# A change to a kernel

A Trainium2 kernel in raw Bass. Each change is traced through the code before it is run; then its result is given, and at the end why.

## The inputs

From the reference program:

~~~python
D_MODEL = 1024
BATCH = 1
SEQ = 256
DEPTH = 2
CHUNK = 64
Q_BLOCK = 128
MLA_HEADS = 8
MLA_NOPE = 64
MLA_ROPE = 32
MLA_V = 64
MLA_Q_RANK = 256
MLA_KV_RANK = 128
ROPE_THETA = 10000.0
CONV_GROUPS = 4
CONV_GROUP_WIDTH = 64
CONV_CH = CONV_GROUPS * CONV_GROUP_WIDTH
CONV_WIDTH = 3
SB_HEADS = 4
SB_HEAD_DIM = 64
SB_WIDTH = SB_HEADS * SB_HEAD_DIM
D_MIX = MLA_HEADS * MLA_V + CONV_CH + SB_WIDTH
IN_SIZES = (MLA_Q_RANK, MLA_KV_RANK, MLA_ROPE,
            CONV_CH, CONV_CH, CONV_CH,
            SB_WIDTH, SB_WIDTH, SB_WIDTH)
IN_COLS = sum(IN_SIZES)
IN_SPLITS = tuple(int(v) for v in np.cumsum(IN_SIZES)[:-1])
PEER_HEADS = 8
PEER_N_KEYS = 128
PEER_N_EXPERTS = PEER_N_KEYS * PEER_N_KEYS
PEER_D_KEY = 256
PEER_HALF = PEER_D_KEY // 2
PEER_TOPK = 16
PEER_TOKEN_BLOCK = 128
LN_EPS = 1e-5
RMS_EPS = 1e-6
DEEPNORM_ALPHA = (2.0 * DEPTH) ** 0.25
DEEPNORM_BETA = (8.0 * DEPTH) ** -0.25
NEG_INF = -1e30
GRID_W = 64
CTX_LEN = 256
HEAD_DIM = 64
N_Q_HEADS = 8
def setup_inputs(seed=0):
    out = dict(first_inputs(seed))
    for name, value in second_inputs(seed + 1).items():
        if name != "x":
            out[name + "_2"] = value
    return out
def setup_inputs(seed=0):
    import zlib
    import numpy as np
    out = dict(_drawn_inputs(seed))
    spreads = {}
    factors = {'q_norm_g': 8.0,
     'kv_norm_g': 8.0,
     'norm_pre_mix_2': 2.801,
     'norm_post_mix_2': 2.749,
     'norm_post_ffn_2': 2.94,
     'sink_2': 64.0}
    for name, (base, spread) in spreads.items():
        noise = np.random.default_rng([zlib.crc32(name.encode()), seed]).standard_normal(out[name].shape)
        drawn = base * np.exp(spread * noise) if base else spread * noise
        out[name] = __import__('jax').numpy.asarray(drawn.astype(out[name].dtype))
    for name, factor in factors.items():
        out[name] = (out[name] * factor).astype(out[name].dtype)
    return out
~~~

## The kernel

This version passes the check below. Parts that the changes do not touch are left out, as marked.

~~~python
import itertools
import math
from contextlib import ExitStack
import numpy as np
import concourse.bass as bass
from concourse import mybir
P = 128
D = 1024
DC = D // P
S = 256
NT = S // P
LAYERS = 2
# ... lines 13 to 32 left out
CONST = {}
# ... lines 34 to 76 left out
def network(nc, d, out):
# ... lines 78 to 80 left out
    with ctx:
        ctx.enter_context(nc.allow_non_contiguous_dma(reason="small vectors and column blocks of weights"))
        def sb(name, shape, dt=f32):
            return ctx.enter_context(nc.sbuf_tensor(name, shape, dt))
        def sem(name):
            return ctx.enter_context(nc.semaphore(name))
        NW, WC = 3, 2048
        WIDE = 36
        NS = 9
        NR = NS - 3
        K_ = sb("consts", [P, NCONST])
        X = sb("X", [P, NT, D])
        XC = sb("XC", [P, NT, D])
        XN = sb("XN", [P, NT, D])
        HT = sb("HT", [P, DC, S])
        HN = sb("HN", [P, D])
        W = sb("W", [P, NW, WC])
        RING = sb("RING", [P, NR, D])
        ACC = sb("ACC", [P, D])
# ... lines 100 to 106 stand in the diff
        MC = sb("MC", [P, 4, MODC])
        KC0 = sb("KC0", [P, 4, S])
        VC0 = sb("VC0", [P, NT, P])
# ... lines 110 to 115 left out
        MV = sb("MV", [P, NT, 2])
# ... lines 117 to 119 left out
        RSD = sb("RSD", [P, NT, 2])
# ... lines 121 to 128 left out
        ACTS = sb("ACTS", [P, PICKS])
        POS = sb("POS", [P, NT], i32)
        WK = sb("WORK", [P, 16384])
        def const(name):
            lo, hi = CONST[name]
            return K_[:, lo:hi]
        ident = const("ident")
# ... lines 136 to 158 left out
        LTT = carve(12800, 3 * S).rearrange("p (c s) -> p c s", c=3)
# ... lines 160 to 188 left out
        LTTB = carve(7716, 3 * P).rearrange("p (c s) -> p c s", c=3)
        QT1B = carve(6916, 1024).rearrange("p (h s) -> p h s", h=H1)
        PQB = carve(5124, 2048).rearrange("p (u s) -> p u s", u=SETS)
        DIAG = carve(5124, 3072).rearrange("p (k n) -> p k n", k=24)
# ... lines 193 to 196 left out
        SLOT = [RING[:, s, :] for s in range(NR)] + [carve(16384 - (NS - s) * D, D) for s in range(NR, NS)]
# ... lines 198 to 206 left out
        for who, nb in (("l", 4), ("c", 2)):
            at = 8704
# ... lines 209 to 221 left out
        filled = sem("filled")
        emptied = {"V": sem("emptied_by_vector"), "A": sem("emptied_by_scalar")}
        w_landed = [sem(f"w_landed{i}") for i in range(2 * NW)]
        w_passed = sem("w_passed")
        v_step, a_step = sem("v_step"), sem("a_step")
# ... lines 227 to 233 stand in the diff
        marks = {}
# ... lines 235 to 250 left out
        def landed(n):
            if n < WIDE:
                return w_landed[place(n)], 16 * (n // (2 * NW) + 1)
# ... lines 254 to 259 stand in the diff
            return marks[kind, p]
        banks, order = {}, []
        by_count = {"V": 0, "A": 0}
        def wait_full(eng, name):
            n = banks[name][0]
            eng.wait_ge(filled, n + 1)
            return BK[n % RB]
        def wait_empty(eng, *names):
            for name in names:
                _, by, count = banks[name]
                eng.wait_ge(emptied[by], count)
# ... lines 271 to 275 left out
        GATES = {("b0", 0): (0, 1), ("b1", 0): (3, 1), ("c0", 1): (0, 2), ("c0", 2): (3, 4), ("l1", 1): (3, 4)}
# ... lines 277 to 287 left out
        def _(pe):
            passed = [0]
            chunks = []
            def open_bank(name, by):
                n = len(order)
                if n >= RB:
                    wait_empty(pe, order[n - RB])
                by_count[by] += 1
                banks[name] = (n, by, by_count[by])
                order.append(name)
                return BK[n % RB]
            def weight(src):
                n = len(chunks)
                k, cols = src.shape[1], src.shape[2]
                at = place(n)
# ... lines 303 to 309 left out
            def last_read(mm, closing):
                if closing:
                    mm.then_inc(filled, 1)
                    chunks[-1]["free"] = (filled, closing)
                else:
                    passed[0] += 1
                    mm.then_inc(w_passed, 1)
# ... lines 317 to 327 stand in the diff
                    mm = pe.transpose(b[0:rows, j * P:(j + 1) * P], a, ident)
                mm.then_inc(filled, 1)
            def cols_of(w_, c0, n, k=DC):
# ... lines 331 to 349 left out
            def ada(p, aw, whos, groups, beside=None):
                nw = len(whos)
                src = aw.rearrange("(k p) n -> p k n", p=P)
                groups = list(groups)
                for kind, q in columns_order(groups):
                    half = groups.index(q) % 2
                    if kind == "mr":
                        at = group_column(q)
# ... lines 358 to 367 left out
                    if q < 8:
                        b = open_bank(("mc", p, q), "A")
                        for j in range(4):
                            mm = pe.matmul(b[:, j * nw:(j + 1) * nw], ROWT[:, half, j * P:(j + 1) * P],
                                           const("who")[:, whos[0]:whos[-1] + 1], start=True, stop=True)
                        mm.then_inc(filled, 1)
                        continue
# ... lines 375 to 381 stand in the diff
                    transposes(("hT", p, i, c2), by[c2 % 2],
# ... lines 383 to 385 left out
            def block1(l):
# ... lines 387 to 390 left out
                def wch(c0, n):
                    return weight(win[:, :, c0:c0 + n])
                w = wch(0, 256)
# ... lines 394 to 400 stand in the diff
                pe.wait_ge(mark("lat", p), 1)
                transposes(("lt", p, 0), "V", [LNQ[:, t, j * P:(j + 1) * P] for j in range(2) for t in range(NT)])
                transposes(("lt", p, 1), "V", [LNQ[:, t, QR:QR + P] for t in range(NT)])
                wait_empty(pe, ("sq", p), ("sk", p))
                for i, (kt, qt) in enumerate(((0, 0), (1, 1), (0, 1))):
# ... lines 406 to 409 left out
                    mm.then_inc(filled, 1)
                w = weight(d["w_uq"][l].rearrange("(k p) n -> p k n", p=P))
                wait_empty(pe, ("lt", p, 0), ("lt", p, 1))
                for t in range(NT):
                    for j, (c0, n) in enumerate(((0, 5 * QK), (5 * QK, 3 * QK))):
# ... lines 415 to 420 left out
                        else:
                            mm.then_inc(filled, 1)
# ... lines 423 to 477 left out
                for t in range(NT):
                    b = open_bank(("mo", p, t), "V")
                    for h in range(H1):
                        for kt in range(t + 1):
                            at = t * 1024 + (h * (t + 1) + kt) * P
                            mm = pe.matmul(b[:, h * VD:(h + 1) * VD], PT1[:, at:at + P], V1[:, kt, h, :],
                                           start=(kt == 0), stop=(kt == t))
                    mm.then_inc(filled, 1)
# ... lines 486 to 491 left out
                for j in range(4):
                    w = weight(wo[:, :, j * 256:(j + 1) * 256])
# ... lines 494 to 500 stand in the diff
                for i in range(4):
# ... lines 502 to 509 left out
                def scores(t, i):
# ... lines 511 to 515 left out
                    mm.then_inc(filled, 1)
# ... lines 517 to 522 left out
            def by_halves(name, by, src, t, tokens, columns):
                b = open_bank(name, by)
                T = slice(t * P, (t + 1) * P)
# ... lines 526 to 539 left out
            def tile1(l, t):
                p, q = f"b{l}", (f"b{l}", t)
                aw = d["ada_w"][l]
                T = slice(t * P, (t + 1) * P)
# ... lines 544 to 549 left out
                win = d["w_in"][l].rearrange("(k p) n -> p k n", p=P)
                by_halves(("in", q, 0), "A", win[:, :, 0:416], t, [(0, 416)], [])
# ... lines 552 to 558 stand in the diff
                for i, (kt, qt) in enumerate(((0, 0),) if t == 0 else ((1, 1), (0, 1))):
                    b = open_bank(("z", q, i), "A")
# ... lines 561 to 563 left out
                    mm.then_inc(filled, 1)
                w = weight(d["w_uq"][l].rearrange("(k p) n -> p k n", p=P))
                wait_empty(pe, ("lt", q))
                for j, (c0, n) in enumerate(((0, 5 * QK), (5 * QK, 3 * QK))):
# ... lines 568 to 572 left out
                    else:
                        mm.then_inc(filled, 1)
# ... lines 575 to 609 left out
                mm.then_inc(filled, 1)
# ... lines 611 to 616 left out
                for h in range(H1):
                    for kt in range(t + 1):
                        at = (h * (t + 1) + kt) * P
                        mm = pe.matmul(b[:, h * VD:(h + 1) * VD], PT1B[:, at:at + P], V1B[:, kt, h, :],
                                       start=(kt == 0), stop=(kt == t))
                mm.then_inc(filled, 1)
# ... lines 623 to 625 left out
                transposes(("cT", q, 1), "A", [XN[:, t, c * P:(c + 1) * P] for c in (4, 5)])
                wait_empty(pe, ("cT", q, 0), ("cT", q, 1))
# ... lines 628 to 634 stand in the diff
                lifted(1)
# ... lines 636 to 641 left out
                def scores(i):
# ... lines 643 to 647 left out
                    mm.then_inc(filled, 1)
# ... lines 649 to 658 left out
                for i, k in enumerate(picks):
                    g = gather(ls, ts, 1, k)
                    pe.wait_ge(rows_in[g % NS], 16 * (g // NS + 1))
                    for hf in range(2):
                        mm = pe.matmul(bs[hf][:, :], DIAG[:, i, :], SLOT[g % NS][:, hf * 512:(hf + 1) * 512],
                                       start=(i == 0), stop=(i == len(picks) - 1))
                        if hf == 0 and i == len(picks) - 1:
                            mm.then_inc(filled, 1)
                    mm.then_inc(slots_passed, 1)
                pe.matmul(bs[1][0:1, 0:1], ident[0:1, 0:1], ident[0:1, 1:2], start=False, stop=True, skip_group_check=True).then_inc(filled, 1)
            def block2(p, l, who, kv_only=False):
                S2, PT2, WB = S2_[who], PT2_[who], WB_[who]
# ... lines 671 to 677 stand in the diff
                at = {"q0": 0, "q1": 256, "kv": 512, "u0": 768, "u1": 1024}
                for i, name in enumerate(todo):
                    w = weight(win[:, :, at[name]:at[name] + 256])
# ... lines 681 to 684 left out
                if not kv_only:
# ... lines 686 to 690 left out
                    for c in range(4):
# ... lines 692 to 695 left out
                        mm.then_inc(filled, 1)
# ... lines 697 to 786 left out
                for j in range(4):
                    w = weight(wo[:, :, j * 256:(j + 1) * 256])
                    if j == 0:
                        wait_empty(pe, ("fo", p, 0), ("fo", p, 1), *[("cT", p, i) for i in range(2) if who == "c"])
# ... lines 791 to 799 stand in the diff
                    bs = []
                    for g, src in enumerate((wg, wu)):
                        w = weight(src[:, :, c * 256:(c + 1) * 256])
                        if c == 0 and g == 0:
                            wait_hT(p, 2)
                        for j in range(2):
# ... lines 806 to 811 left out
                            if g == 1 and j == 0:
                                mm.then_inc(filled, 1)
# ... lines 814 to 817 left out
                for c in range(NF // 2):
                    w = weight(wd[c])
                    for t in range(NT):
                        for hf in range(2):
# ... lines 822 to 825 left out
                            if c == NF // 2 - 1 and (t, hf) != (1, 1):
                                mm.then_inc(filled, 1)
# ... lines 828 to 831 left out
            pe.wait_ge(mark("cact", "all"), 1)
# ... lines 833 to 856 stand in the diff
                    pass
        @block.sync
        def _(sp):
            early = CONST["who"][1]
            sp.dma_start(K_[:, 0:early], d["consts"][:, 0:early]).then_inc(ident_in, 16)
# ... lines 862 to 865 left out
            for e in stream:
                if e is chunks[2 * NW]:
                    sp.dma_start(X[:, :, :], d["x"][0].rearrange("(t p) n -> p t n", p=P)).then_inc(x_loaded, 16)
                if e is chunks[12]:
                    sp.dma_start(K_[:, early:NCONST], d["consts"][:, early:NCONST]).then_inc(consts_in, 16)
                if e is chunks[8 * NW]:
                    sp.dma_start(XC[:, :, :], d["ctx_2"][0].rearrange("(t p) n -> p t n", p=P)).then_inc(ctx_loaded, 16)
                if "dst" in e:
                    n = e["n"]
                    if held_before(n) >= 0:
                        sp.wait_ge(*chunks[held_before(n)]["free"])
                    sp.dma_start(e["dst"], e["src"]).then_inc(landed(n)[0], 16)
                else:
                    if e["after"]:
                        sp.wait_ge(*e["after"])
                    for dst, src in e["pairs"]:
                        sp.dma_start(dst, src).then_inc(e["landed"], 16)
            sp.wait_ge(mark("xu", "l1"), 2 * NT)
            sp.dma_start(out[0].rearrange("(t p) n -> p t n", p=P), X[:, :, :]).then_inc(stored, 16)
            sp.wait_ge(stored, 16)
        @block.gpsimd
        def _(gp):
            gp.wait_ge(mark("cleared", "all"), 1)
            for s, (a, pq, pk, cw) in enumerate((("ada_b", "q_norm_g", "kv_norm_g", "conv_w"),) * 2):
                gp.dma_start(CIN[0:48, s, :], d[a][s].rearrange("(r c) -> r c", c=P)).then_inc(vectors, 16)
                gp.dma_start(CIN[48:50, s, :], d[pq][s].rearrange("(r c) -> r c", c=P)).then_inc(vectors, 16)
                gp.dma_start(CIN[50:51, s, :], d[pk][s].rearrange("(r c) -> r c", c=P)).then_inc(vectors, 16)
                gp.dma_start(CIN[51:57, s, :], d[cw][s].rearrange("w (r c) -> (w r) c", c=P)).then_inc(vectors, 16)
            for s in range(2):
                gp.dma_start(CIN[0:48, 2 + s, :], d["b_ada_2"][s].rearrange("(r c) -> r c", c=P)).then_inc(vectors, 16)
                gp.dma_start(CIN[48:56, 2 + s, :], d["norm_pre_mix_2"][s].rearrange("(r c) -> r c", c=P)).then_inc(vectors, 16)
# ... lines 897 to 902 stand in the diff
            for l in range(LAYERS):
                for t in range(NT):
                    for table in range(2):
                        rows = d[("peer_u", "peer_v")[table]].rearrange("l e n -> (l e) n")
                        for k in range(PICKS):
                            g = gather(l, t, table, k)
                            if table == 0 and k % GP == 0:
                                gp.wait_ge(mark("routed", f"b{l}"), t * GROUPS + k // GP + 1)
                            if g >= NS:
                                gp.wait_ge(*given_back(g - NS))
                            if g < NR:
                                gp.wait_ge(*[e for e in stream if "dst" in e][WIDE - NW + g // 2]["free"])
# ... lines 915 to 917 left out
        def stepper(eng, chain):
            n, last = {}, [None]
            def do(ins, s=chain):
                n[s.name] = n.get(s.name, 0) + 1
                ins.then_inc(s, 1)
                last[0] = (s, n[s.name])
            def settle():
                eng.wait_ge(*last[0])
# ... lines 926 to 929 left out
        def _(act):
            do, settle, n = stepper(act, a_step)
            A = act.activation
            def free(name, ins):
                do(ins, emptied["A"])
                assert n[emptied["A"].name] == banks[name][2] and banks[name][1] == "A", name
            def copy(name, out_, src=None, scale=1.0):
                b = wait_full(act, name)
                free(name, A(out_, b[:, :] if src is None else src(b), ACT.Copy, scale=scale))
# ... lines 939 to 951 left out
            def modulate(p, i, chunks=(1, 3)):
                m, sh = MODS[p], (0 if i == 0 else 16)
                for c2 in chunks:
                    b = wait_full(act, ("hT", p, i, c2))
                    for j in range(2):
                        c = 2 * c2 + j
                        ins = A(HT[:, c, :], b[:, j * S:(j + 1) * S], ACT.Identity,
                                bias=MC[:, m, sh + c:sh + c + 1], scale=MC[:, m, sh + 8 + c:sh + 9 + c])
                        free(("hT", p, i, c2), ins) if j else do(ins)
            def ada(p, whos, groups):
                nw, groups = len(whos), list(groups)
                for kind, q in columns_order(groups):
# ... lines 964 to 968 left out
                             lambda b: b[:, 0:4 * nw].rearrange("p (u n) -> p n u", n=nw))
# ... lines 970 to 976 stand in the diff
                    pass
            def block1(l):
# ... lines 979 to 1014 left out
                for t in range(NT):
                    act.wait_ge(mark("smax", p), t + 1)
                    w = (t + 1) * P
                    for h in range(H1):
                        s_ = S1[:, t * 1024 + h * w:t * 1024 + (h + 1) * w]
                        ins = A(s_, s_, ACT.Exp, bias=MX8[:, t, h:h + 1], accum_out=SUM8[:, t, h:h + 1])
# ... lines 1021 to 1048 left out
            def tile1(l, t):
                p, q = f"b{l}", (f"b{l}", t)
                T = slice(t * P, (t + 1) * P)
                m, steps = MODS[p], 4 * t
                def lifted(i):
                    sh = 16 * i
                    for hf in range(2):
                        b = wait_full(act, ("hT", q, i, hf))
                        for j in range(4):
                            c = 4 * hf + j
                            ins = A(HT[:, c, T], b[:, j * P:(j + 1) * P], ACT.Identity,
                                    bias=MC[:, m, sh + c:sh + c + 1], scale=MC[:, m, sh + 8 + c:sh + 9 + c])
# ... lines 1061 to 1078 left out
                for j in range(3):
                    ins = A(LTTB[:, j, :], b[:, j * P:(j + 1) * P], ACT.Copy, scale=COLV[:, l, 48 + j:49 + j])
# ... lines 1081 to 1107 left out
                for h in range(H1):
                    s_ = S1B[:, h * w:(h + 1) * w]
                    ins = A(s_, s_, ACT.Exp, bias=MX8[:, t, h:h + 1], accum_out=SUM8[:, t, h:h + 1])
# ... lines 1111 to 1134 left out
                for i, k in enumerate(BY_PE[ls, ts]):
                    ins = A(DIAG[:, i, :], ident, ACT.Copy, scale=ACTS[:, k:k + 1])
# ... lines 1137 to 1244 left out
            c0 = block2("c0", 0, "c")
# ... lines 1246 to 1250 left out
            all_of(ada("b0", [0], FIRST))
# ... lines 1252 to 1260 stand in the diff
            gelu(0, 0)
            next(c0)
            all_of(ada("b1", [0], SECOND))
# ... lines 1264 to 1276 left out
            act.wait_ge(mark("xu", "c0"), 2)
# ... lines 1278 to 1284 left out
        def _(ve):
            do, settle, n = stepper(ve, v_step)
            def free(name, ins):
                do(ins, emptied["V"])
                assert n[emptied["V"].name] == banks[name][2] and banks[name][1] == "V", name
# ... lines 1290 to 1299 stand in the diff
                    do(ve.bn_aggr(MV[:, t, :], parts[:, t, :, :]))
                settle()
                do(ve.tensor_tensor(VE[:, :, 0], MV[:, :, 0], MV[:, :, 0], ALU.mult))
# ... lines 1303 to 1322 left out
            def normalise(p, i, src, eps, rms, dst, done):
                stats(p, i, src, eps, rms)
                for t in range(NT):
                    if rms:
                        ins = ve.tensor_scalar(dst[:, t, :], src[:, t, :], RSD[:, t, 0:1], None, ALU.mult)
                    else:
                        ins = ve.tensor_scalar(dst[:, t, :], src[:, t, :], MV[:, t, 0:1], RSD[:, t, 0:1],
# ... lines 1330 to 1332 left out
            def modulate(p, i):
                m, sh = MODS[p], (0 if i == 0 else 16)
                for c2 in (0, 2):
                    b = wait_full(ve, ("hT", p, i, c2))
                    for j in range(2):
                        c = 2 * c2 + j
                        ins = ve.tensor_scalar(HT[:, c, :], b[:, j * S:(j + 1) * S], MC[:, m, sh + 8 + c:sh + 9 + c],
# ... lines 1340 to 1459 left out
            def dots(p, l, t, rounds):
# ... lines 1461 to 1469 left out
            def sums(l, t, rounds):
                k0, nr = rounds
                for k in range(PER * k0, PER * (k0 + nr)):
# ... lines 1473 to 1479 left out
                    if k < 2:
                        ins = ve.tensor_scalar(acc, SLOT[g % NS], ACTS[:, k:k + 1], None, ALU.mult)
                    else:
                        ins = ve.scalar_tensor_tensor(out=acc, in0=SLOT[g % NS], scalar=ACTS[:, k:k + 1], in1=acc,
                                                      op0=ALU.mult, op1=ALU.add)
                    ins.then_inc(slots_free, 1)
            def stage(l, t, table, plan):
                p = f"b{l}"
                if table == 0 and (l or t):
                    do(ve.tensor_copy(HB[:, :], HN[:, :]))
                    settle()
                for k in range(ROUNDS):
                    sums(l, t, (k, 1)) if table else dots(p, l, t, (k, 1))
                    for step in plan.get(k, ()):
                        next(step, None)
                ve.wait_ge(slots_free, vector_done(gather(l, t, table + 1, 0)))
                if table == 0:
                    do(ve.tensor_copy(ACTS[:, 0:1], ACTS[:, 0:1]), mark("dots", p))
                    softmax_weights(p, t)
                    ve.wait_ge(mark("gelu", p), t + 1)
                    do(ve.tensor_tensor(ACTS[:, :], ACTS[:, :], GW[:, t, :], ALU.mult), mark("weighed", p))
                    settle()
                    return
                if (l, t) in SHARED:
                    q = ("b1", SHARED.index((l, t)))
                    for hf in range(2):
                        b = wait_full(ve, ("sum", q, hf))
                        c = slice(hf * 512, (hf + 1) * 512)
                        free(("sum", q, hf), ve.tensor_tensor(ACC[:, c], ACC[:, c], b[:, :], ALU.add))
                    settle()
                do(ve.tensor_tensor(HB[:, :], HB[:, :], ACC[:, :], ALU.add))
                settle()
                do(ve.tensor_tensor(HB[:, :], HB[:, :], GA[:, GATES[p, 0][1], :], ALU.mult))
                settle()
                do(ve.scalar_tensor_tensor(out=X[:, t, :], in0=X[:, t, :], scalar=ALPHA, in1=HB[:, :],
                                           op0=ALU.mult, op1=ALU.add))
                settle()
                moments(p, t)
# ... lines 1518 to 1525 left out
            def inverse(p, t, both=False):
                std_seen[p] += 1
                ve.wait_ge(mark("std", p), std_seen[p])
# ... lines 1529 to 1542 stand in the diff
                do(ve.tensor_scalar(XN[:, t, :], X[:, t, :], MV[:, t, 0:1], RSD[:, t, 0:1], ALU.subtract, ALU.mult),
                   mark("y", p))
            def tile1(l, t):
                p, q = f"b{l}", (f"b{l}", t)
# ... lines 1547 to 1553 stand in the diff
                    do(ve.memset(SKZB, 0.0), mark("zeroed", p))
                    finish_mod(p, p, l, 0, False, 0)
# ... lines 1556 to 1642 left out
                free(("mo", q), ve.tensor_tensor(XN[:, t, 0:512].rearrange("p (h n) -> p h n", h=H1),
                                                 b[:, :].rearrange("p (h n) -> p h n", h=H1),
                                                 RS8[:, t, :].unsqueeze(2).to_broadcast([P, H1, VD]), ALU.mult))
# ... lines 1646 to 1654 stand in the diff
                    c = slice(hf * 512, (hf + 1) * 512)
                    free(("mx", q, hf), ve.tensor_tensor(XN[:, t, c], b[:, :], GA[:, gs[0], c], ALU.mult))
                settle()
                do(ve.scalar_tensor_tensor(out=X[:, t, :], in0=X[:, t, :], scalar=ALPHA, in1=XN[:, t, :], op0=ALU.mult, op1=ALU.add))
# ... lines 1659 to 1665 stand in the diff
                yield
# ... lines 1667 to 1670 left out
            def block1(l):
                p = f"b{l}"
                gs = GATES[p, 0]
                if l == 0:
                    ve.wait_ge(x_loaded, 16)
                normalise(p, 1, X, LN_EPS, False, XN, mark("y", p))
# ... lines 1677 to 1691 stand in the diff
                b = wait_full(ve, ("ch", p))
                free(("ch", p), ve.tensor_tensor(UU[:, :, 2:S + 2], two(b[:, :]), CC, ALU.mult))
# ... lines 1694 to 1729 left out
                for j in range(2):
                    ins = ve.tensor_scalar(LTT[:, j, :], b[:, j * S:(j + 1) * S], COLV[:, l, 48 + j:49 + j], None, ALU.mult)
# ... lines 1732 to 1797 left out
                for t in range(NT):
                    b = wait_full(ve, ("mo", p, t))
                    free(("mo", p, t), ve.tensor_tensor(XN[:, t, 0:512].rearrange("p (h n) -> p h n", h=H1),
                                                        b[:, :].rearrange("p (h n) -> p h n", h=H1),
# ... lines 1802 to 1808 stand in the diff
                    b = wait_full(ve, ("mx", p, j))
                    c = slice(j * 256, (j + 1) * 256)
# ... lines 1811 to 1819 left out
                for _ in route(p, l, 0, 0):
                    pass
# ... lines 1822 to 1828 stand in the diff
                stage(l, 0, 0, every)
                for _ in choices:
# ... lines 1831 to 1863 stand in the diff
                do(ve.reciprocal(RSD[:, :, 0], SD[:, :, 0]))
                settle()
            def rows_over_root(p, i):
                inverse_root(p, i)
                for t in range(NT):
                    ins = ve.tensor_scalar(XN[:, t, :], X[:, t, :], RSD[:, t, 0:1], None, ALU.mult)
                    do(ins, mark("y", p)) if t else do(ins)
                settle()
            def block2(p, l, who, kv_only=False):
# ... lines 1873 to 1875 left out
                if who == "c":
                    for half in range(1 if kv_only else 2):
# ... lines 1878 to 1884 stand in the diff
                    do(ve.memset(WB, 0.0), mark("zero", p))
                if p == "c0":
# ... lines 1887 to 2039 left out
                else:
                    wait_empty(ve, *names)
                    residual(4, gs[1])
                yield
# ... lines 2044 to 2050 stand in the diff
                    for _ in s:
# ... lines 2052 to 2058 stand in the diff
                stage(t, 1 - t, 1, {**{k: [a] for k in (0, 1)}, **{8 + (23 * i) // 20: [a] for i in range(5 * GROUPS)}})
                finish(a)
# ... lines 2061 to 2085 left out
~~~

## The check

Each version is built for the chip and then run in the instruction-level simulator with its race detector on. The run must end, and the outputs must be finite and agree with the reference within bounds. A version can fail by a data race, a semaphore race, a deadlock, NaN or inf, wrong values, a read of memory that it has not written, or a refusal by the build. The simulator fills memory that was never written with NaN and refuses most reads of bytes that still belong to an earlier tile.

## Change 1, to the kernel above

~~~diff
--- before.py
+++ after.py
@@ -100,7 +100,7 @@
         JUNK = ACC[:, :].bitcast(bf16).rearrange("p (e n) -> p e n", e=2)
         GA = sb("GA", [P, 5, D])
         ROWT = sb("ROWT", [P, 2, 512])
-        ROWS = sb("ROWS", [P, 2, D])
+        ROWM = sb("ROWM", [P, D])
         COLV = sb("COLV", [P, 5, P])
         CACT = sb("CACT", [P, DC, 32])
         CR = sb("CR", [P, 3, MODC])
@@ -227,7 +227,7 @@
         ident_in, consts_in, conditions = sem("ident_in"), sem("consts_in"), sem("conditions")
         x_loaded, ctx_loaded = sem("x_loaded"), sem("ctx_loaded")
         vectors = sem("vectors")
-        rows_landed, rows_read = sem("rows_landed"), sem("rows_read")
+        row_vectors, rows_landed, wide_rows = sem("row_vectors"), sem("rows_landed"), sem("wide_rows")
         slots_free, slots_passed = sem("slots_free"), sem("slots_passed")
         rows_in = [sem(f"gathered{i}") for i in range(NS)]
         stored = sem("stored")
@@ -254,6 +254,9 @@
             return w_landed[place(n)], 16 * (WIDE // (2 * NW) + (n - WIDE) // NW + 1)
         def held_before(n):
             return n - 2 * NW if n < WIDE + NW else n - NW
+        ROW_AT = {"ada_1": 0, "ada_2": 2, "ln1_g": 4, "ln1_b": 6, "ln2_g": 8, "ln2_b": 10, "ada2_1": 12, "ada2_2": 14,
+                  "post_mix": 16, "post_ffn": 18}
+        NROWS = 20
         def mark(kind, p):
             if (kind, p) not in marks:
                 marks[kind, p] = sem(f"{kind}_{p}")
@@ -317,11 +320,14 @@
                     chunks[-1]["free"] = (w_passed, passed[0])
             def load(pairs, landed, after=None):
                 stream.append({"pairs": pairs, "landed": landed, "after": after})
-            nrows = [0]
-            def load_rows(a, b):
-                load([(ROWS[:, 0, :], a.partition_broadcast(P)), (ROWS[:, 1, :], b.partition_broadcast(P))],
-                     rows_landed, (rows_read, nrows[0]) if nrows[0] else None)
-                nrows[0] += 1
+            def spread_into(b, kind, l, hf, start):
+                r = ROW_AT[kind] + l
+                return pe.matmul(b[:, :], ident[0:NROWS, r:r + 1].to_broadcast([NROWS, P]), ROWM[0:NROWS, hf * 512:(hf + 1) * 512],
+                                 start=start, stop=True)
+            def spread(name, kind, l):
+                for hf in range(2):
+                    b = open_bank((*name, hf), "V")
+                    spread_into(b, kind, l, hf, True).then_inc(filled, 1)
             def transposes(name, by, parts, rows=P):
                 b = open_bank(name, by)
                 for j, a in enumerate(parts):
@@ -375,7 +381,9 @@
                     for who in (u for u in whos if (p, u) in GATES):
                         b = open_bank(("ga", p, who, (q - 8) // 2, q % 2), "A")
                         pe.matmul(b[:, :], const("who")[:, who:who + 1].to_broadcast([P, P]), ROWT[:, half, :],
-                                  start=True, stop=True).then_inc(filled, 1)
+                                  start=True, stop=False)
+                        spread_into(b, ("ada_" if p[0] == "b" else "ada2_") + "12"[(q - 8) // 2], int(p[1]), q % 2, False)\
+                            .then_inc(filled, 1)
             def modulated(p, i, ny, by="VA"):
                 pe.wait_ge(mark("y", p), ny)
                 for c2 in range(4):
@@ -394,7 +402,6 @@
                 wait_hT(p, 0)
                 by_tokens(("ql", p), "A", w, 256, HT)
                 by_tokens(("kl", p), "A", wch(256, 160), 160, HT)
-                load_rows(d["ada_b"][l][2 * D:3 * D], d["ada_b"][l][5 * D:6 * D])
                 for name, c0, by in (("cb", 416, "A"), ("cc", 672, "A"), ("ch", 928, "V"), ("sq", 1184, "A"), ("sk", 1440, "A")):
                     by_columns((name, p), by, wch(c0, 256), HT)
                 by_tokens(("sv", p), "A", wch(1696, 256), 256, HT)
@@ -494,7 +501,6 @@
                     if j == 0:
                         wait_empty(pe, *[("cT", p, i) for i in range(3)])
                     by_tokens(("mx", p, j), "V", w, 256, HT)
-                load_rows(d["ln1_g"][l], d["ln1_b"][l])
                 ada(p, aw, [0], SECOND)
                 modulated(p, 2, 2)
                 pe.wait_ge(mark("skn", p), 32)
@@ -552,7 +558,6 @@
                 by_halves(("in", q, 1), "A", win[:, :, 416:928], t, [], [0, 128, 256, 384])
                 by_halves(("in", q, 2), "A", win[:, :, 928:1440], t, [], [0, 128, 256, 384])
                 by_halves(("in", q, 3), "A", win[:, :, 1440:1952], t, [(256, 256)], [0, 128])
-                load_rows(d["ada_b"][l][2 * D:3 * D], d["ada_b"][l][5 * D:6 * D])
                 pe.wait_ge(mark("lat", p), t + 1)
                 transposes(("lt", q), "A", [LNQB[:, j * P:(j + 1) * P] for j in range(3)])
                 wait_empty(pe, ("in", q, 3))
@@ -628,7 +633,8 @@
                 pe.wait_ge(mark("conv", p), t + 1)
                 for hf in range(2):
                     by_halves(("mx", q, hf), "V", wo[:, :, hf * 512:(hf + 1) * 512], t, [(0, 512)], [])
-                load_rows(d["ln1_g"][l], d["ln1_b"][l])
+                spread(("ln1", p, t, 0), "ln1_g", l)
+                spread(("ln1", p, t, 1), "ln1_b", l)
                 load([(SKNB[:, :, 0, :], d["peer_k1"][l].rearrange("h n d -> n h d")),
                       (SKNB[:, :, 1, :], d["peer_k2"][l].rearrange("h n d -> n h d"))],
                      mark("skn", p), (filled, len(order)))
@@ -671,7 +677,6 @@
                 V, VA = ("V", "VA") if who == "l" else ("A", "AA")
                 if p == "l1":
                     ada("l1", d["w_ada_2"][1], [1], GATE2)
-                    load_rows(d["b_ada_2"][1][5 * D:6 * D], d["norm_post_ffn_2"][1])
                 modulated(p, 0, 1, VA)
                 win = d["w_in_2"][l].rearrange("(k p) n -> p k n", p=P)
                 todo = ["kv"] if kv_only else ["q0", "q1", "kv", "u0", "u1"]
@@ -791,9 +796,10 @@
                     by_tokens(("mx", p, j), V, w, 256, HT)
                 if p == "l0":
                     ada("l1", d["w_ada_2"][1], [1], GATE1)
-                    load_rows(d["b_ada_2"][1][2 * D:3 * D], d["norm_post_mix_2"][1])
                 yield
                 modulated(p, 2, 2, VA)
+                if who == "l":
+                    spread(("post", "l1", l), ("post_mix", "post_ffn")[l], 1)
                 wg = d["w_gate_2"][l].rearrange("(k p) n -> p k n", p=P)
                 wu = d["w_up_2"][l].rearrange("(k p) n -> p k n", p=P)
                 for c in range(NF // 2):
@@ -833,24 +839,29 @@
             ada("b0", d["ada_w"][0], [0], FIRST)
             pe.wait_ge(vectors, 16 * 17)
             transposes(("col", 0), "A", [CIN[:, s, :] for s in range(4)])
+            pe.wait_ge(row_vectors, 16 * 10)
             block1(0)
             ada("c0", d["w_ada_2"][0], [1, 2], FIRST + SECOND + GATE1 + GATE2, beside=lambda i: gather(0, 0, 0, 6 * i + 8))
-            load_rows(d["b_ada_2"][0][2 * D:3 * D], d["b_ada_2"][0][5 * D:6 * D])
             ada("b1", d["ada_w"][1], [0], FIRST, beside=lambda i: gather(0, 0, 0, 10 * i + 64))
-            load_rows(d["norm_post_mix_2"][0], d["norm_post_ffn_2"][0])
+            spread(("post", "c0", 0), "post_mix", 0)
+            spread(("post", "c0", 1), "post_ffn", 0)
             c0 = block2("c0", 0, "c")
             next(c0)
             ada("b1", d["ada_w"][1], [0], SECOND)
-            load_rows(d["ln2_g"][0], d["ln2_b"][0])
+            spread(("ln2", "b0", 0, 0), "ln2_g", 0)
+            spread(("ln2", "b0", 0, 1), "ln2_b", 0)
             tile1(1, 0)
-            load_rows(d["ln2_g"][0], d["ln2_b"][0])
+            spread(("ln2", "b0", 1, 0), "ln2_g", 0)
+            spread(("ln2", "b0", 1, 1), "ln2_b", 0)
             tile1(1, 1)
-            load_rows(d["ln2_g"][1], d["ln2_b"][1])
+            spread(("ln2", "b1", 0, 0), "ln2_g", 1)
+            spread(("ln2", "b1", 0, 1), "ln2_b", 1)
             for _ in c0:
                 pass
             for _ in block2("c1", 1, "c", kv_only=True):
                 pass
-            load_rows(d["ln2_g"][1], d["ln2_b"][1])
+            load([(HN[:, :], d["ln2_g"][1].partition_broadcast(P)), (GA[:, 3, :], d["ln2_b"][1].partition_broadcast(P))],
+                 rows_landed, (mark("dots", "b1"), 2))
             ada("l1", d["w_ada_2"][1], [1], SECOND, beside=lambda i: gather(1, 1, 1, PICKS - 6))
             for p, l in (("l0", 0), ("l1", 1)):
                 for _ in block2(p, l, "l"):
@@ -897,6 +908,13 @@
                 gp.dma_start(CIN[56:64, 2 + s, :], d["norm_pre_ffn_2"][s].rearrange("(r c) -> r c", c=P)).then_inc(vectors, 16)
                 gp.dma_start(SINK[:, s, :], d["sink_2"][s].partition_broadcast(P)).then_inc(vectors, 16)
             gp.dma_start(POS[:, :], d["positions"][0].rearrange("(t p) -> p t", p=P)).then_inc(vectors, 16)
+            for name, (src, c0) in {"ada_1": ("ada_b", 2 * D), "ada_2": ("ada_b", 5 * D), "ln1_g": ("ln1_g", 0), "ln1_b": ("ln1_b", 0),
+                                    "ln2_g": ("ln2_g", 0), "ln2_b": ("ln2_b", 0), "ada2_1": ("b_ada_2", 2 * D),
+                                    "ada2_2": ("b_ada_2", 5 * D), "post_mix": ("norm_post_mix_2", 0),
+                                    "post_ffn": ("norm_post_ffn_2", 0)}.items():
+                gp.dma_start(ROWM[ROW_AT[name]:ROW_AT[name] + 2, :], d[src][:, c0:c0 + D]).then_inc(row_vectors, 16)
+            gp.dma_start(HN[:, :], d["ln1_g"][0].partition_broadcast(P)).then_inc(wide_rows, 16)
+            gp.dma_start(ACC[:, :], d["ln1_b"][0].partition_broadcast(P)).then_inc(wide_rows, 16)
             gp.wait_ge(filled, banks["mx", "b0", 3][0] + 1)
             for e, keys in enumerate((d["peer_k1"], d["peer_k2"])):
                 gp.dma_start(SKN[:, :, e, :], keys[0].rearrange("h n d -> n h d")).then_inc(mark("skn", "b0"), 16)
@@ -970,7 +988,12 @@
                     else:
                         for who in (u for u in whos if (p, u) in GATES):
                             at = GATES[p, who][(q - 8) // 2]
-                            copy(("ga", p, who, (q - 8) // 2, q % 2), GA[:, at, (q % 2) * 512:(q % 2 + 1) * 512])
+                            name, dst = ("ga", p, who, (q - 8) // 2, q % 2), GA[:, at, (q % 2) * 512:(q % 2 + 1) * 512]
+                            if p[0] == "b":
+                                b = wait_full(act, name)
+                                free(name, A(dst, b[:, :], ACT.Identity, bias=const("one")))
+                            else:
+                                copy(name, dst)
                     yield
             def all_of(steps):
                 for _ in steps:
@@ -1252,9 +1275,6 @@
             copy(("col", 0), COLV[:, 0:4, :], lambda b: b[:, :].rearrange("p (s c) -> p s c", s=4))
             block1(0)
             early = ada("c0", [1, 2], FIRST + SECOND + GATE1 + GATE2)
-            for _ in range(22):
-                next(early)
-            act.wait_ge(mark("gated", "b0"), 1)
             all_of(early)
             weigh(0, 0)
             all_of(ada("b1", [0], FIRST))
@@ -1290,10 +1310,6 @@
             def copy(name, out_, src=None):
                 b = wait_full(ve, name)
                 free(name, ve.tensor_copy(out_, b[:, :] if src is None else src(b)))
-            nrows = [0]
-            def rows_here():
-                nrows[0] += 1
-                ve.wait_ge(rows_landed, 32 * nrows[0])
             def mean_squares(p, parts):
                 settle()
                 for t in range(NT):
@@ -1529,14 +1545,24 @@
                 c = slice(0, 2 if both else 1)
                 do(ve.reciprocal(RSD[:, t, c], SD[:, t, c]))
                 settle()
-            def scaled_rows(p, t):
+            def scaled_rows(kind, p, t):
                 inverse(p, t)
-                rows_here()
-                do(ve.scalar_tensor_tensor(out=X[:, t, :], in0=X[:, t, :], scalar=MV[:, t, 0:1], in1=ROWS[:, 0, :],
+                for i, scalar in enumerate((MV, RSD)):
+                    for hf in range(2):
+                        c = slice(hf * 512, (hf + 1) * 512)
+                        b = wait_full(ve, (kind, p, t, i, hf))
+                        free((kind, p, t, i, hf), ve.scalar_tensor_tensor(
+                            out=X[:, t, c], in0=X[:, t, c], scalar=scalar[:, t, 0:1], in1=b[:, :],
+                            op0=(ALU.subtract, ALU.mult)[i], op1=(ALU.mult, ALU.add)[i]))
+                    settle()
+            def scaled_last(p, t):
+                inverse(p, t)
+                ve.wait_ge(rows_landed, 32)
+                do(ve.scalar_tensor_tensor(out=X[:, t, :], in0=X[:, t, :], scalar=MV[:, t, 0:1], in1=HN[:, :],
                                            op0=ALU.subtract, op1=ALU.mult))
                 settle()
-                do(ve.scalar_tensor_tensor(out=X[:, t, :], in0=X[:, t, :], scalar=RSD[:, t, 0:1], in1=ROWS[:, 1, :],
-                                           op0=ALU.mult, op1=ALU.add), rows_read)
+                do(ve.scalar_tensor_tensor(out=X[:, t, :], in0=X[:, t, :], scalar=RSD[:, t, 0:1], in1=GA[:, 3, :],
+                                           op0=ALU.mult, op1=ALU.add), mark("last_rows", "b1"))
                 settle()
             def standard(p, t):
                 inverse(p, t)
@@ -1547,7 +1573,7 @@
                 gs = GATES[p, 0]
                 T = slice(t * P, (t + 1) * P)
                 w, n = (t + 1) * 512, (t + 1) * P
-                scaled_rows(f"b{l - 1}", t)
+                scaled_rows("ln2", f"b{l - 1}", t)
                 moments(p, t)
                 if t == 0:
                     do(ve.memset(UUB[:, :, 0:2], 0.0))
@@ -1646,9 +1672,6 @@
                 settle()
                 do(ve.tensor_copy(RTB[:, 2:3], RTB[:, 2:3]), mark("co", p))
                 wait_empty(ve, *[("ga", p, 0, t, hf) for hf in range(2)])
-                rows_here()
-                g = GA[:, gs[t], :]
-                do(ve.scalar_tensor_tensor(out=g, in0=g, scalar=1.0, in1=ROWS[:, t, :], op0=ALU.add, op1=ALU.add), rows_read)
                 yield
                 for hf in range(2):
                     b = wait_full(ve, ("mx", q, hf))
@@ -1659,7 +1682,7 @@
                 settle()
                 moments(p, t)
                 yield
-                scaled_rows(p, t)
+                scaled_rows("ln1", p, t)
                 moments(p, t)
                 if t == 0:
                     finish_mod(p, p, l, 1, False, 0)
@@ -1677,15 +1700,9 @@
                 if l == 0:
                     wait_empty(ve, ("col", 0))
                 finish_mod(p, p, l, 0, False, 0)
-                def finish_gate(half, bias, s):
-                    wait_empty(ve, *[("ga", p, 0, half, hf) for hf in range(2)])
-                    g = GA[:, gs[half], :]
-                    do(ve.scalar_tensor_tensor(out=g, in0=g, scalar=1.0, in1=bias, op0=ALU.add, op1=ALU.add), s)
                 do(ve.memset(UU[:, :, 0:2], 0.0))
                 do(ve.memset(SKZ, 0.0), mark("zero", p))
                 modulate(p, 0)
-                rows_here()
-                do(ve.tensor_copy(GA[:, 4, :], ROWS[:, 1, :]))
                 if l == 0:
                     angles()
                 wait_empty(ve, ("cb", p), ("cc", p))
@@ -1802,7 +1819,7 @@
                                                         RS8[:, t, :].unsqueeze(2).to_broadcast([P, H1, VD]), ALU.mult))
                 settle()
                 do(ve.tensor_copy(RT[:, 0:1], RT[:, 0:1]), mark("co", p))
-                finish_gate(0, ROWS[:, 0, :], rows_read)
+                wait_empty(ve, *[("ga", p, 0, 0, hf) for hf in range(2)])
                 for i in (0, 2):
                     copy(("cT", p, i), HT[:, (0, 0, 6)[i]:(0, 0, 6)[i] + 2, :], lambda b: two(b[:, :]))
                 for j in range(4):
@@ -1822,7 +1839,7 @@
                 ve.wait_ge(mark("first", p), 1)
                 choices = (step for t, g in [(0, 1), (0, 2), (0, 3)] + [(1, g) for g in range(GROUPS)] for step in route(p, l, t, g))
                 def gate():
-                    finish_gate(1, GA[:, 4, :], mark("gated", p))
+                    wait_empty(ve, *[("ga", p, 0, 1, hf) for hf in range(2)])
                     yield
                 every = {k: [choices] * (1 + k % 2) for k in range(ROUNDS)}
                 every[15] = [choices] * 2 + [gate()]
@@ -1831,33 +1848,32 @@
                     pass
             def layer_norm(p, i, parts=None):
                 stats(p, i, X, LN_EPS, False, parts)
-                rows_here()
-                for t in range(NT):
-                    do(ve.scalar_tensor_tensor(out=X[:, t, :], in0=X[:, t, :], scalar=MV[:, t, 0:1], in1=ROWS[:, 0, :],
+                ve.wait_ge(wide_rows, 32)
+                for t in range(NT):
+                    do(ve.scalar_tensor_tensor(out=X[:, t, :], in0=X[:, t, :], scalar=MV[:, t, 0:1], in1=HN[:, :],
                                                op0=ALU.subtract, op1=ALU.mult))
                 settle()
                 for t in range(NT):
-                    do(ve.scalar_tensor_tensor(out=X[:, t, :], in0=X[:, t, :], scalar=RSD[:, t, 0:1], in1=ROWS[:, 1, :],
-                                               op0=ALU.mult, op1=ALU.add), rows_read if t == NT - 1 else v_step)
+                    do(ve.scalar_tensor_tensor(out=X[:, t, :], in0=X[:, t, :], scalar=RSD[:, t, 0:1], in1=ACC[:, :],
+                                               op0=ALU.mult, op1=ALU.add))
                 settle()
             def gate_rows(p, whos):
                 gates = [GATES[p, u] for u in whos]
                 wait_empty(ve, *[("ga", p, u, half, hf) for u in whos for half in range(2) for hf in range(2)])
-                for op in (ALU.add, ALU.mult):
-                    rows_here()
-                    for i, gs in enumerate(gates):
-                        for half in range(2):
-                            do(ve.tensor_tensor(GA[:, gs[half], :], GA[:, gs[half], :], ROWS[:, half, :], op),
-                               rows_read if i == len(gates) - 1 and half else v_step)
-                    settle()
-                    yield
+                for half in range(2):
+                    for hf in range(2):
+                        c = slice(hf * 512, (hf + 1) * 512)
+                        b = wait_full(ve, ("post", p, half, hf))
+                        for i, gs in enumerate(gates):
+                            ins = ve.tensor_tensor(GA[:, gs[half], c], GA[:, gs[half], c], b[:, :], ALU.mult)
+                            free(("post", p, half, hf), ins) if i == len(gates) - 1 else do(ins)
+                settle()
             def gate_row(p, u, half):
                 wait_empty(ve, *[("ga", p, u, half, hf) for hf in range(2)])
-                rows_here()
-                g = GA[:, GATES[p, u][half], :]
-                do(ve.tensor_tensor(g, g, ROWS[:, 0, :], ALU.add))
-                settle()
-                do(ve.tensor_tensor(g, g, ROWS[:, 1, :], ALU.mult), rows_read)
+                for hf in range(2):
+                    g = GA[:, GATES[p, u][half], hf * 512:(hf + 1) * 512]
+                    b = wait_full(ve, ("post", p, half, hf))
+                    free(("post", p, half, hf), ve.tensor_tensor(g, g, b[:, :], ALU.mult))
                 settle()
             def inverse_root(p, i):
                 ve.wait_ge(mark("std", p), i)
@@ -1878,7 +1894,8 @@
                         for q, u in (("c", 2), ("l", 1)):
                             finish_mod(f"{q}{l}", p, 2 + l, half, True, u)
                     if not kv_only:
-                        yield from gate_rows(p, (1, 2))
+                        gate_rows(p, (1, 2))
+                        yield
                 gs = GATES[("c0", 2) if p == "c0" else ("c0", 1) if p == "l0" else ("l1", 1)]
                 do(ve.memset(KZN, 0.0))
                 if not kv_only:
@@ -2044,7 +2061,10 @@
             do(ve.memset(CACT[:, :, :], 0.0))
             do(ve.memset(CIN, 0.0), mark("cleared", "all"))
             def closing(l, t):
-                scaled_rows(f"b{l}", t)
+                if t == 0:
+                    scaled_rows("ln2", f"b{l}", t)
+                else:
+                    scaled_last(f"b{l}", t)
                 yield
             def finish(*steps):
                 for s in steps:
@@ -2052,7 +2072,7 @@
                         pass
             c0, c1 = block2("c0", 0, "c"), block2("c1", 1, "c", kv_only=True)
             block1(0)
-            stage(0, 0, 1, {k: [c0] for k in (0, 3, 5, 10, 16, 20, 22, 26, 30)})
+            stage(0, 0, 1, {k: [c0] for k in (0, 3, 8, 14, 18, 20, 24, 29)})
             for t in range(NT):
                 a = tile1(1, t)
                 stage(t, 1 - t, 0, {k: [a] for k in (0, 1, 4, 11, 12, 14, 16, 17, 19, 23, 28)})
~~~

### Trace

1. Hunks in order.
- `ROWS [P,2,D]` (8 KiB a partition) becomes `ROWM [P,D]` (4 KiB).
- `rows_read` goes; `row_vectors` and `wide_rows` are added.
- `ROW_AT` gives 20 row numbers.
- `load_rows` goes; `spread_into` and `spread` broadcast a ROWM row through PSUM banks tagged "V".
- The `ga` group gets a second matmul.
- All `load_rows` calls go. `spread` calls enter `tile1`, `block2` and the main sequence, and one `load` fills HN and GA[3].
- Pool gains ten ROWM DMAs plus HN and ACC.
- ACT adds 1 for "b" gates and loses the `gated` wait.
- Vector: `scaled_rows`, `scaled_last`, `layer_norm`, `gate_rows` and `gate_row` are rewritten, and the plan of `c0` goes from 9 to 8 entries.

2. ROWM contents. The dict has ten entries, each writing rows `ROW_AT[name]:ROW_AT[name] + 2`, so rows 0 to 19 are written, matching `NROWS = 20`. Columns 2D and 5D of the 6D bias match the old slices. Each DMA adds 16, so the total is 160, and PE does `pe.wait_ge(row_vectors, 16 * 10)` before `block1(0)`. Only the full total is awaited; the Trainium skill's DMA page warns that DMAs in flight together on one semaphore can fill a smaller count for each other. Does a spread precede this wait? Only `ada("b0", ..., FIRST)` does. The c0 call lists FIRST + SECOND + GATE1 + GATE2, so gates appear to be groups apart from FIRST; its definition is left out.

3. The broadcast matmul. `ident[0:NROWS, r:r + 1].to_broadcast([NROWS, P])` is 20x128, and the moving operand is 20x512. Both start at partition 0, and the output is 512 fp32, one bank. Every output row equals ROWM row r. Partitions 20 to 127 of ROWM are never read. In the `ga` group, matmul one has `start=True, stop=False` and two has `start=False, stop=True`, back to back into the same bank. The Trainium skill's PSUM page says the second adds where the first set the bits, over the same 128x512. Only the second increments `filled`.

4. Row choice. p="b0", q=8: "ada_1"+0. q=11: "ada_2"+0. p="c0": "ada2_x"+0 for both whos; who 1 there is l0's gate, layer 0. p="l1": rows 13 and 15. These equal the old biases. For b the old value was g+1+bias; ACT now adds 1 as `bias=const("one")`. For c and l the old first pass was ADD and the second MULT, so a plain copy followed by the post-norm multiply is the same.

5. Is `const("one")` present and loaded? CONST is left out, so presence cannot be read here. If it lies below `early`, ACT is covered by the PE's use of the early constants through `filled`. If it is late, the order rests on a `consts_in` wait in left-out lines. This stays open.

6. The removed `gated` wait. It guarded GA[4], which held b0's second bias. The line `do(ve.tensor_copy(GA[:, 4, :], ROWS[:, 1, :]))`, which wrote it, is gone, and so is its reader, `finish_gate(1, GA[:, 4, :], mark("gated", p))`. Does c0's write of GA[0], shared with b0, lose its order? Vector reads GA[0] for `mx` in b0, then normalises and raises `y`. PE does `modulated(p, 2, 2)` before the c0 ada, and ACT's copy waits for the c0 bank. That chain survives without `gated`. c0 does not write GA[1], b0's other gate.

7. First layer norm. Two DMAs add 32 to `wide_rows`, and Vector waits 32. HN and ACC receive ln1_g[0] and ln1_b[0]; printed `block1` is called with l=0 only. Is ACC or JUNK written before? The printed writers are `sums` and the stage end, both later. Left-out lines could use JUNK earlier, but nothing printed does. Later overwrites of ACC are on Vector after `settle()`.

8. `scaled_rows`. Names: PE opens ("ln1", p, t, i, hf) and ("ln2", "b0", t, i, hf); Vector waits the same tuples in the same i, hf order. There is one PSUM input, b, with in0 in SBUF and [P,1] scalars in SBUF. Pass 0 computes (X-mean)*gain; `settle` waits on the last emptied count; pass 1 computes X*rstd+bias. That matches the old formula. Each `free` increments `emptied["V"]` once per bank, four per call against four opened.

9. V order in the ring, which the assertion checks. PE: `mx` 0, `mx` 1, then four ln1. Vector: `mx` frees, `moments`, yield, `scaled_rows("ln1")`. Same order. PE's four ln2 b0 t=0 banks open before tile1(1,0), and that tile's first act is `scaled_rows("ln2", ...)`. The four `post c0` banks precede `block2("c0")`, whose first Vector step reaches `gate_rows`: half 0 hf 0, 1, then half 1, freed on the last gate. For ln2 b1 t=0, PE opens before c0's remainder; the plan that calls `closing(1, 0)` is left out. The c blocks use "A" for the banks opened through `V` and `VA`. The caller of `gate_row` is also left out; PE puts its spread after `modulated(p, 2, 2, VA)`.

10. Hang by held banks? `post c0` stays full until `stage(0, 0, 1)`, k=0. `stage(0, 0, 0)` needs routing banks from block1 and ACT's weigh and gelu, which come from work before or beside it. PE may stall inside c0, but nothing printed in `stage(0, 0, 0)` needs that progress. The SKNB load's `(filled, len(order))` now counts four ln1 banks; they open once older banks empty, and those are freed by Vector and ACT without SKNB. No cycle shows.

11. Plan length. Old `gate_rows` yielded twice; now there is one yield after it. Nine entries become eight, so c0 stops at the same place.

12. The last load. SP waits `dots b1` at 2, raised at the end of `stage(1, 1, 0)`. HN's printed last reader, `HB <- HN`, is at that stage's start; GA[3] was last used by tile1(1,1)'s `mx`. Both precede. Could the SP wait starve that stage? Weights behind this load belong to `ada("l1", SECOND)`, paced by gather(1,1,1,PICKS-6), after table 0. Two DMAs give 32, matching `ve.wait_ge(rows_landed, 32)`.

13. After it: l1's GATE1 rewrites GA[3] on ACT, and nobody printed waits on `last_rows`. The order comes otherwise. l0's PE work begins with `modulated(p, 0, 1)` on l0's `y`, which Vector can raise only after X's last normalisation, and GATE1 follows in PE order. ACT waits for that bank, so the read is over.

14. Gates without a Vector finish. `wait_empty` on `ga` remains at each removed finish: half 0 before `mx`, half 1 in `gate()`, half t in tile1. So Vector sees ACT's writes before reading.

15. Weighing. No printed line gives a fault. The riskiest new access is the reuse of GA[3] and HN for the final rows, closed by `(mark("dots", "b1"), 2)` and by l0's `y`. Residual risk lies in the unseen `const("one")`, the unseen callers that fix the V order, and early uses of JUNK. The forecast is that the version passes.

Verdict before the run: it passes the check (chance of passing: 75 in 100).

### Result

The version passed the check.

## Why change 1 passed

A near version deadlocked:

~~~text
DeadlockException: Deadlock detected!
simulate(): machine quiescent with 10 timeline(s) still parked — deadlock:
  Core 0: DVE waits for ACT, ACT waits for DVE.
  Core 0: DVE is stuck at I-13518 (EventSemaphore, just before kernel.py:1327): emptied_by_scalar (Sem102) is 177 and must be >= 265. ACT I-10953 (Activation, kernel.py:1082) would add 1, but comes 9 instructions after I-10943, where ACT is stuck; 173 more instructions would add to it.
[cut]
~~~

From that version to this one:

~~~diff
--- before.py
+++ after.py
@@ -2073,5 +2073,5 @@
             c0, c1 = block2("c0", 0, "c"), block2("c1", 1, "c", kv_only=True)
             block1(0)
-            stage(0, 0, 1, {k: [c0] for k in (0, 3, 5, 10, 16, 20, 22, 26, 30)})
+            stage(0, 0, 1, {k: [c0] for k in (0, 3, 8, 14, 18, 20, 24, 29)})
             for t in range(NT):
                 a = tile1(1, t)
~~~

Vector's `block2("c0", 0, "c")` is a generator that the plan of `stage(0, 0, 1, ...)` advances one segment per entry. `gate_rows` used to yield once after each of its two passes. It now runs straight through, with one `yield` after the call, so c0 has one segment fewer. PE and ACT do only `next(c0)` before they go on to the b1 work. PE resumes c0 after `tile1(1, 0)` and `tile1(1, 1)`; the lines in which ACT does its tiles and resumes c0 are left out. Vector must stop at that same boundary. Eight entries, `(0, 3, 8, 14, 18, 20, 24, 29)`, stop there.

The near version kept nine. The ninth `next` took Vector into the part of c0 that PE reaches only after the tiles, and the message shows that ACT had not reached it either. The message fits: DVE waits for `emptied_by_scalar` 265 while it stands at 177, 88 short. ACT is stuck 9 instructions before the activation at kernel.py:1082, which by line offset is likely `lifted` in `tile1`. ACT needs a mark that Vector raises only in `moments`, at the end of this same stage. The wait at kernel.py:1327 is in code left out, so which c0 step issues it is not shown.

The deciding rule comes from the code and the message: in-order engines must cross shared work in an order that closes no cycle of waits.

On a chip. No chip run of this version is shown, and a pass in the simulator leaves that open.

The trace in hindsight. The forecast was right. Step 11 decided it: two yields became one and "Nine entries become eight, so c0 stops at the same place". The plans do hold nine and eight entries, and the near run confirms that one extra entry hangs. Step 11 did not name the boundary, which is PE's and ACT's single `next(c0)` before the tiles. Step 1 is loose in one point: `spread_into` also writes the `ga` banks, which are opened with the tag "A", so not every such bank is tagged "V". Steps 5, 7 and 9 rested partly on left-out lines: the place of `const("one")`, early uses of `JUNK`, and the callers that fix the order of "V" banks. The pass settles these for the simulator. Step 10 looked for a hang in held banks and found none, which agrees with the pass.

To carry over. When a change removes a yield from a generator that a stage plan advances by counted entries, recount the entries against the yields. Check that the last one stops where the other engines leave that same block.
